# A change to a kernel

A Trainium2 kernel in Tile. Each change is traced through the code before it is run; then its result is given, and at the end why.

## The inputs

From the reference program:

~~~python
D_MODEL = 1024
BATCH = 1
SEQ = 2048
DEPTH = 1
DEC_BATCH = 1
DEC_SEQ = 1024
PAST_LEN = 128
MIX_WIDTH = D_MODEL
FOURIER_WIDTH = MIX_WIDTH // 2
FOURIER_GROUP_DIM = 128
FOURIER_GROUPS = FOURIER_WIDTH // FOURIER_GROUP_DIM
SGU_WIDTH = MIX_WIDTH - FOURIER_WIDTH
SGU_HEAD_DIM = 128
SGU_HEADS = SGU_WIDTH // SGU_HEAD_DIM
CHUNK = 128
IN_COLS = FOURIER_WIDTH + 2 * SGU_WIDTH
D_FF = 2816
CONV_WIDTH = 3
EPS = 1e-6
kernel_name = "fnet_gmlp_hybrid_encoder"
_drawn_inputs = setup_inputs
def setup_inputs(seed: int = 0) -> dict:
    key = jax.random.key(seed)
    ks = jax.random.split(key, 16)
    f32 = jnp.float32
    nrm = lambda k, shp, sc: jax.random.normal(k, shp, f32) * sc
    gain = lambda k, shp: 1.0 + 0.05 * jax.random.normal(k, shp, f32)
    return {
        "x_prompt": jax.random.normal(ks[0], (BATCH, SEQ, D_MODEL), f32),
        "x_sample": jax.random.normal(ks[1], (DEC_BATCH, DEC_SEQ, D_MODEL), f32),
        "pre_mix_norm": gain(ks[2], (DEPTH, D_MODEL)),
        "w_in": nrm(ks[3], (DEPTH, D_MODEL, IN_COLS), D_MODEL ** -0.5),
        "sgu_norm": gain(ks[4], (DEPTH, SGU_HEADS, SGU_HEAD_DIM)),
        "w_spatial": nrm(ks[5], (DEPTH, SGU_HEADS, CHUNK, CHUNK), CHUNK ** -0.5),
        "b_spatial": nrm(ks[6], (DEPTH, SGU_HEADS, CHUNK), 0.02),
        "w_out": nrm(ks[7], (DEPTH, MIX_WIDTH, D_MODEL), MIX_WIDTH ** -0.5),
        "post_mix_norm": gain(ks[8], (DEPTH, D_MODEL)),
        "pre_ffn_norm": gain(ks[9], (DEPTH, D_MODEL)),
        "w_up": nrm(ks[10], (DEPTH, D_MODEL, 2 * D_FF), D_MODEL ** -0.5),
        "conv_w": nrm(ks[11], (DEPTH, CONV_WIDTH, 2 * D_FF), CONV_WIDTH ** -0.5),
        "conv_b": nrm(ks[12], (DEPTH, 2 * D_FF), 0.02),
        "w_down": nrm(ks[13], (DEPTH, D_FF, D_MODEL), D_FF ** -0.5),
        "post_ffn_norm": gain(ks[14], (DEPTH, D_MODEL)),
    }
def setup_inputs(seed=0):
    import zlib
    import numpy as np
    out = dict(_drawn_inputs(seed))
    spreads = {}
    factors = {'b_spatial': 4.877, 'conv_b': 3.523}
    for name, (base, spread) in spreads.items():
        noise = np.random.default_rng([zlib.crc32(name.encode()), seed]).standard_normal(out[name].shape)
        drawn = base * np.exp(spread * noise) if base else spread * noise
        out[name] = __import__('jax').numpy.asarray(drawn.astype(out[name].dtype))
    for name, factor in factors.items():
        out[name] = (out[name] * factor).astype(out[name].dtype)
    return out
~~~

## The kernel

This version passes the check below. Parts that the changes do not touch are left out, as marked.

~~~python
import math
from collections import defaultdict
from contextlib import ExitStack
import numpy as np
import concourse.bass as bass
import concourse.tile as tile
from concourse import mybir
from concourse._compat import with_exitstack
F32 = mybir.dt.float32
F32R = mybir.dt.float32r
I32 = mybir.dt.int32
AF = mybir.ActivationFunctionType
ALU = mybir.AluOpType
D = 1024
FF = 2816
NFT = FF // 128
EPS = 1e-6
NT = 3072
SEQS = (2048, 1024)
TOK0 = (0, 2048)
def _tiles(b, par, kt):
    if b == 0:
        return 4 * par + kt, 8 + 4 * par + kt
    return 16 + 4 * par + kt, 16 + 4 * par + 2 + kt
# ... lines 25 to 31 left out
):
    nc = tc.nc
    U = ctx.enter_context(tc.tile_pool(name="u", bufs=43))
    H = ctx.enter_context(tc.tile_pool(name="h", bufs=14))
    C = ctx.enter_context(tc.tile_pool(name="c", bufs=1))
    S = ctx.enter_context(tc.tile_pool(name="s", bufs=3))
    def unit(name, dt=F32, shape=(128, 1024)):
        return U.tile(list(shape), dt, tag="u", name=name)
    def half(name, dt=F32, shape=(128, 512)):
        return H.tile(list(shape), dt, tag="h", name=name)
    consts = []
    def const(name, src, shape):
        t = C.tile(list(shape), F32, name=name, tag=name)
        consts.append((t, src))
        return t
    def const_load():
        for t, src in consts:
            nc.sync.dma_start(t, src)
        consts.clear()
# ... lines 51 to 66 left out
    power = C.tile([128, 8], F32, name="power")
    nc.gpsimd.memset(power, -0.5)
    class Rsqrt:
        def __init__(self, ss, k, n, name, out=None):
            v = S.tile([128, k], F32, tag=f"nv{k}", name=f"{name}_v")
            self.y = S.tile([128, k], F32, tag=f"ny{k}", name=f"{name}_y") if out is None else out
            nc.gpsimd.tensor_scalar(v, ss, 1.0 / n, EPS, op0=ALU.mult, op1=ALU.add)
            nc.gpsimd.tensor_tensor(self.y, v, power[:, :k], op=ALU.pow)
        def col(self, i):
            return self.y[:, i : i + 1]
    def split(src, h, l, eng=None):
        nc.scalar.copy(h, src)
        (eng or vec).tensor_tensor(l, src, h.bitcast(F32), op=ALU.subtract)
    def split_scaled(src, col, h, l):
        nc.scalar.mul(h, src, col)
        vec.scalar_tensor_tensor(l, src, col, h.bitcast(F32), op0=ALU.mult, op1=ALU.subtract)
    PS = ctx.enter_context(tc.tile_pool(name="ps", bufs=8, space=bass.MemoryType.PSUM))
    def bank(name):
        return PS.tile([128, 512], F32, tag="b", name=name)
    events = defaultdict(list)
    LOAD, PREP, MM, OUT, STORE = range(5)
    def at(slot, order, fn, *args):
        events[slot].append((order, len(events[slot]), fn, args))
    B11, B21, T4, T2, T3, T1, B22 = range(7)
    def right_sums(t1, b11, b12, b21, b22, last=True):
        nc.gpsimd.tensor_tensor(t1, b12, b11, op=ALU.subtract)
        nc.gpsimd.tensor_tensor(b12, b22, b12, op=ALU.subtract)
        nc.gpsimd.tensor_tensor(b11, b12, b11, op=ALU.add)
        if last:
            nc.gpsimd.tensor_tensor(b21, b11, b21, op=ALU.subtract)
    class Stage:
        def __init__(self, name, n, srcs):
            self.name, self.n, self.srcs = name, n, srcs
            self.raw, self.op = {}, [None] * 7
        def load(self, j, parts=(0, 2)):
            for a in parts:
                m = min(2, self.n - a)
                if m > 0:
                    r = unit(f"sr{self.name}{j}{a}", F32, (128, 2, 512))
                    self.srcs(j, a, m, r)
                    self.raw.setdefault(j, []).extend(r[:, i] for i in range(m))
        def prep(self, j, ks=range(4)):
            for k in ks:
                if k >= self.n:
                    return
                r = self.raw[j][k]
                t = unit(f"so{self.name}{j}{k}", F32R, (128, 2, 512))
                nc.scalar.copy(t[:, 0], r)
                eng = vec if k % 2 == 0 or self.name == 'x0' and j in (B11, T2) else nc.gpsimd
                eng.tensor_tensor(t[:, 1], r, t[:, 0].bitcast(F32), op=ALU.subtract)
                self.raw[j][k] = None
                self.op[j] = (self.op[j] or []) + [t]
    class Step:
        POOL = ()
        ORDER = tuple(range(7))
        def __init__(self, stage, nm):
            self.stage, self.nm, self.n = stage, nm, stage.n
            self.w, self.p = {}, {}
        def load(self):
            self.raw = [unit(f"ra{i}{self.nm}", F32, (128, 8, 128))[:, : 2 * self.n] for i in range(2)]
            self.fetch()
        def sums(self):
            n = self.n
            a11, a12 = self.raw[0][:, :n], self.raw[0][:, n:]
            a21, a22 = self.raw[1][:, :n], self.raw[1][:, n:]
            s1, s2, s3, s4 = (half(f"s{i}{self.nm}", F32, (128, 4, 128))[:, :n] for i in range(4))
            nc.gpsimd.tensor_tensor(s1, a21, a22, op=ALU.add)
            nc.gpsimd.tensor_tensor(s2, s1, a11, op=ALU.subtract)
            nc.gpsimd.tensor_tensor(s3, a11, a21, op=ALU.subtract)
            nc.gpsimd.tensor_tensor(s4, a12, s2, op=ALU.subtract)
            self.left = [a11, a12, a22, s2, s3, s1, s4]
        def prep(self, j):
            if j < 3:
                n = self.n
                src = (self.raw[0][:, :n], self.raw[0][:, n:], self.raw[1][:, n:])[j]
            else:
                src = self.left[j]
            t = unit(f"w{j}{self.nm}", F32R, (128, 2, 4, 128))[:, :, : self.n]
            split(src, t[:, 0], t[:, 1], nc.gpsimd if j in self.POOL else None)
            self.w[j] = t
        def mm(self, j):
            ps = self.p[j] = bank(f"p{j}{self.nm}")
            w, op, n = self.w.pop(j), self.stage.op[j], self.n
            for k in range(n):
                for a, b in ((0, 0), (0, 1), (1, 0)):
                    nc.tensor.matmul(
                        ps, lhsT=w[:, a, k], rhs=op[k][:, b], start=k == 0 and a + b == 0, stop=k == n - 1 and a == 1
                    )
# ... lines 155 to 175 left out
        def quads(self, i):
            return (self.c21, self.c22) if i else (self.c11, self.c12)
    def place(s, step, which=None):
        step.s0, step.by = (s, 1) if which is None else (s + which, 2)
    def pos(step, k):
        return step.s0 + min(k, 0) + step.by * min(max(k, 0), 6) + max(k - 6, 0)
    def steps(step, ahead=2):
        at(pos(step, -6), LOAD, step.load)
        at(pos(step, -ahead), PREP - 0.2, step.sums)
        products(step)
    def products(step):
        for i, j in enumerate(step.ORDER):
            at(pos(step, i) - 2, PREP, step.prep, j)
            at(pos(step, i), MM, step.mm, j)
            at(pos(step, i), OUT, step.post, j)
    def turnover(s, stage, order=tuple(range(7)), lead=6, span=10):
        for n in range(28):
            j, k = order[n // 4], n % 4
            d = s - lead + n * span // 28
            if k % 2 == 0:
                at(d - 3, LOAD, stage.load, j, (k,))
            at(d, PREP + 0.1, stage.prep, j, (k,))
    rd = const("rd", rdft, [128, 128])
# ... lines 199 to 201 left out
    rall = C.tile([128, 24], F32, name="rall")
# ... lines 203 to 205 left out
    def wft_load(q):
        wft.append(unit(f"wft{q}", F32, (128, 4, 256)))
        nc.sync.dma_start(wft[q], wfT[:, :, q * 256 : q * 256 + 256])
    def ws_load():
        raws["ws"] = half("wsr", F32, (128, 4, 128))
        nc.sync.dma_start(raws["ws"], wsT)
        nc.sync.dma_start(gsg, g_sgu)
    def ws_split():
        split(raws.pop("ws"), wsh, wsl)
# ... lines 215 to 230 left out
    def wf_store():
        for e in range(2):
            for i in range(4):
                nc.sync.dma_start(wf_d[e, i], wf[e][i].bitcast(F32).rearrange("p k n -> p (k n)"))
    def wf_reload(i):
        for e in range(2):
            wf[e][i] = unit(f"wg{e}{i}", F32R, (128, 2, 512))
            nc.sync.dma_start(wf[e][i].bitcast(F32).rearrange("p k n -> p (k n)"), wf_d[e, i])
    stats = {}
    class Stat:
        def __init__(self, pr):
            self.pr, self.xc = pr, []
            stats[pr] = self
        def load(self):
            for j in range(2):
                t = unit(f"xc{self.pr}{j}")
                nc.sync.dma_start(t, xc[2 * self.pr + j])
                self.xc.append(t)
        def scale(self):
            pr = self.pr
            ss = S.tile([128, 2], F32, tag="ss1", name=f"ss1_{pr}")
            for j in range(2):
                nc.scalar.activation(self.xc[j], self.xc[j], AF.Square, accum_out=ss[:, j : j + 1])
            self.ss = ss
        def root(self):
            pr = self.pr
            self.r = Rsqrt(self.ss, 2, D, f"r1_{pr}", out=rall[:, 2 * pr : 2 * pr + 2])
    class Fourier:
        def __init__(self, n):
            self.n = n
        def load(self):
            self.xr = unit(f"xT{self.n}")
            nc.sync.dma_start(self.xr, xT[self.n])
        def prep(self):
            self.h, self.l = unit(f"xh{self.n}", F32R), unit(f"xl{self.n}", F32R)
            split(self.xr, self.h, self.l)
        def mm(self, ks=range(8)):
            if ks[0] == 0:
                self.pz = bank(f"pz{self.n}")
            for k in ks:
                xs = slice(k * 128, (k + 1) * 128)
                for a, e in ((self.h, 0), (self.h, 1), (self.l, 0)):
                    nc.tensor.matmul(
                        self.pz, lhsT=a[:, xs], rhs=wf[e][k // 2][:, k % 2],
                        start=k == 0 and a is self.h and e == 0, stop=k == 7 and a is self.l,
                    )
        def out(self):
            self.zt = half(f"z{self.n}")
            vec.tensor_scalar(self.zt, self.pz, stats[self.n // 2].r.col(self.n % 2), None, op0=ALU.mult)
        def store(self):
            nc.sync.dma_start(z_d[self.n], self.zt)
    class Heads(Stage):
        def load(self, q):
            a, b = q % 2, q // 2
            ts = [unit(f"wr{q}{i}", F32, (128, 2, 512)) for i in range(2)]
            for i, t in enumerate(ts):
                k = 4 * a + 2 * i
                nc.sync.dma_start(t, wuv[k : k + 2, :, 1 - b].rearrange("k p n -> p k n"))
            raws["uv", q] = ts
        def scale(self, q):
            for k in range(4):
                t = raws["uv", q][k // 2][:, k % 2]
                vec.tensor_scalar(t, t, gpre[:, 4 * (q % 2) + k : 4 * (q % 2) + k + 1], None, op0=ALU.mult)
        def sums(self, i):
            b11, b21, b12, b22 = (raws["uv", q][i] for q in range(4))
            t1 = unit(f"wt1{i}", F32, (128, 2, 512))
            right_sums(t1, b11, b12, b21, b22)
            for j, t in ((T4, b21), (T2, b11), (T3, b12), (T1, t1), (B22, b22)):
                self.raw.setdefault(j, []).extend([t[:, 0], t[:, 1]])
        def prep_first(self, j):
            q = (B11, B21).index(j)
            self.raw[j] = [t[:, e] for t in raws["uv", q] for e in range(2)]
            self.prep(j)
    class Gate(Step):
        def __init__(self, stage, pr):
            super().__init__(stage, f"g{pr}")
            self.pr = pr
        def fetch(self):
            for i in range(2):
                nc.sync.dma_start(self.raw[i].rearrange("p k n -> p (k n)"), xT[2 * self.pr + i])
# ... lines 311 to 329 left out
        def gelu(self, t, j):
            nc.scalar.activation(t[:, j], t[:, j], AF.Gelu_apprx_tanh, scale=stats[self.pr].r.col(j))
        def vout(self, j):
            if j == 0:
                self.vs = S.tile([128, 8], F32, tag="vs", name=f"vs{self.nm}")
            self.gelu(self.v2, j)
            sq = half(f"sq{self.nm}{j}")
            for hd in range(4):
                cs = slice(hd * 128, (hd + 1) * 128)
                nc.scalar.activation(
                    sq[:, cs], self.v2[:, j, cs], AF.Square, accum_out=self.vs[:, 4 * j + hd : 4 * j + hd + 1]
                )
        def uout(self, j):
            self.gelu(self.u2, j)
        def vscale(self):
            self.rv = Rsqrt(self.vs, 8, 128, f"rv{self.nm}")
        def vnorm(self, j):
            v2 = self.v2
            for hd in range(4):
                cs = slice(hd * 128, (hd + 1) * 128)
                vec.scalar_tensor_tensor(
                    v2[:, j, cs], v2[:, j, cs], self.rv.col(4 * j + hd), gsg[:, cs], op0=ALU.mult, op1=ALU.mult
                )
        def vsplit(self):
            self.vh = unit(f"vh{self.nm}", F32R, (128, 2, 512))
            self.vl = unit(f"vl{self.nm}", F32R, (128, 2, 512))
            split(self.v2, self.vh, self.vl)
        def spatial(self):
            self.sv = []
            for hp in range(2):
# ... lines 360 to 367 left out
                self.sv.append(sv)
        def gate(self):
            for hd in range(4):
                cs = slice(hd * 128, (hd + 1) * 128)
                e = hd % 2
                vec.scalar_tensor_tensor(
                    self.u2[:, :, cs],
                    self.sv[hd // 2][:, e * 256 : (e + 1) * 256].rearrange("p (j c) -> p j c", j=2),
                    bsp[:, hd : hd + 1], self.u2[:, :, cs], op0=ALU.add, op1=ALU.mult,
                )
        def turn(self):
            pr = self.pr
            self.b = 0 if pr < 8 else 1
            self.q4 = SEQS[self.b] // 4
            self.p0 = 128 * (pr if self.b == 0 else pr - 8)
            self.mir = self.p0 >= self.q4
            self.pt = []
            for j in range(2):
                pt = bank(f"pt{self.nm}{j}")
                for hd in range(4):
                    o = pt[:, hd * 128 : (hd + 1) * 128]
                    i = self.u2[:, j, hd * 128 : (hd + 1) * 128]
                    if self.mir:
                        nc.tensor.matmul(o, lhsT=i, rhs=jt, start=True, stop=True)
                    else:
                        nc.tensor.transpose(o, i, idt)
                self.pt.append(pt)
        def turned(self):
            self.gT = unit(f"gT{self.nm}", F32, (128, 4, 2, 128))
            for j in range(2):
                off = 64 * ((1 - j) if self.mir else j)
                vec.tensor_copy(
                    self.gT[:, :, :, off : off + 64],
                    self.pt[j].rearrange("p (h e c) -> p h e c", h=4, e=2),
                )
        def gstore(self):
            t0, p0, q4, gT = TOK0[self.b], self.p0, self.q4, self.gT
            if not self.mir:
                nc.sync.dma_start(gT_d[:, :, t0 + p0 : t0 + p0 + 128], gT[:, :, 0])
                nc.sync.dma_start(gT_d[:, :, t0 + 512 + p0 : t0 + 512 + p0 + 128], gT[:, :, 1])
                return
            me = t0 + (1024 if self.b == 0 else 256)
            jo = 2 * q4 - 1 - p0 - 127
            nc.sync.dma_start(gT_d[:, :, me + 512 + jo : me + 512 + jo + 128], gT[:, :, 1])
            if p0 == q4:
                nc.sync.dma_start(gT_d[:, :, me + jo + 1 : me + jo + 128], gT[:, :, 0, 0:127])
                nc.sync.dma_start(gT_d[:, :, me : me + 1], gT[:, :, 0, 127:128])
            else:
                nc.sync.dma_start(gT_d[:, :, me + jo + 1 : me + jo + 129], gT[:, :, 0])
    NB = 12
    SB, SA = NB, NB + 7 * 12
    fourier = [Fourier(n) for n in range(24)]
    for pr in range(12):
        Stat(pr)
    heads = Heads("g", 4, None)
    def begin():
        for i in (-1, 0):
            nc.sync.dma_start(*consts.pop(i))
        wft_load(0)
        fourier[0].load()
        for q in range(1, 4):
            wft_load(q)
        fourier[1].load()
        stats[0].load()
        const_load()
        fourier[0].prep()
        for k in range(9):
            if k < 8:
                fold(k)
            if k > 0:
                fourier[0].mm([k - 1])
            if k == 5:
                fourier[1].prep()
        stats[0].scale()
        stats[0].root()
    def fourier_events(s, f):
        if s > 1:
            at(s - 2, LOAD if s > 2 else MM + 0.1, f.load)
        if s > 0:
            if s > 1:
                at(s - 1, PREP, f.prep)
            at(s, MM, f.mm)
        at(s, OUT, f.out)
        at(s + 3, STORE, f.store)
    at(0, MM, begin)
    for n in range(24):
        fourier_events(n if n < NB else SA + n - NB, fourier[n])
    for pr in range(12):
        if 0 < 2 * pr < NB:
            at(2 * pr - 2, LOAD if pr > 1 else MM + 0.1, stats[pr].load)
            at(2 * pr - 1, PREP + 0.3, stats[pr].scale)
            at(2 * pr - 1, OUT + 0.5, stats[pr].root)
    at(10, STORE, wf_store)
    for q, s in enumerate((1, 2, 3, 4)):
        at(s, LOAD + 0.5, heads.load, q)
        at(s + 2, PREP + 0.5, heads.scale, q)
    at(4, PREP + 0.6, heads.prep_first, B11)
    at(5, OUT + 0.6, heads.prep_first, B21)
    at(7, PREP + 0.5, heads.sums, 0)
    at(8, PREP + 0.5, heads.sums, 1)
    for j, s in ((T4, 9), (T2, 10), (T3, 11), (T1, 12), (B22, 13)):
        at(s, PREP + 0.6, heads.prep, j)
    at(7, LOAD + 0.5, ws_load)
    at(9, PREP + 0.5, ws_split)
    for i in range(4):
        at(SA - 6 + i, LOAD, wf_reload, i)
    for pr in range(12):
        s = SB + 7 * pr
        g = Gate(heads, pr)
        place(s, g)
        steps(g)
        if 2 * pr >= NB:
            at(s - 5, LOAD, stats[pr].load)
            at(s - 3, OUT + 0.5, stats[pr].scale)
            at(s - 2, OUT + 0.5, stats[pr].root)
        at(s + 1, OUT + 0.2, g.vout, 0)
        at(s + 5, OUT + 0.2, g.vout, 1)
        at(s + 7, OUT + 0.6, g.vscale)
        at(s + 6, OUT + 0.3, g.uout, 1)
        at(s + 7, OUT + 0.3, g.uout, 0)
        at(s + 8, OUT + 0.5, g.vnorm, 0)
        at(s + 8, OUT + 0.5, g.vnorm, 1)
        at(s + 10, PREP + 0.5, g.vsplit)
        at(s + 13, MM + 0.5, g.spatial)
        at(s + 13, OUT + 0.5, g.gate)
        at(s + 15, MM + 0.5, g.turn)
        at(s + 15, OUT + 0.5, g.turned)
        at(s + 16, STORE, g.gstore)
    gpm = None
    pmt = C.tile([128, 2], F32R, name="pmt")
    WP, WQ, WG, W4 = [], [], [], []
    def pm_load():
        nonlocal gpm
        gpm = unit("gpm")
        nc.sync.dma_start(gpm, g_pm)
        pmr = S.tile([128, 2], F32, tag="pmr", bufs=1, name="pmr")
        nc.sync.dma_start(pmr, pm)
        vec.tensor_copy(pmt, pmr)
    def wg_load(i):
        raws["g", i] = unit(f"wgr{i}")
        nc.sync.dma_start(raws["g", i], wg[i])
    def wg_split(i):
        h, l = unit(f"wgh{i}", F32R), unit(f"wgl{i}", F32R)
        split(raws.pop(("g", i)), h, l)
        WG.append((h, l, 128))
    def wf_load(key, i, s1, s2):
        n = s1.shape[0]
        a, b = unit(f"w{key}a{i}"), unit(f"w{key}b{i}")
        nc.sync.dma_start(a[:n], s1)
        nc.sync.dma_start(b[:n], s2)
        raws[key, i] = (a, b, n)
    def wf_split(key, i, op, to):
        a, b, n = raws.pop((key, i))
        nc.gpsimd.tensor_tensor(a[:n], a[:n], b[:n], op=op)
        h, l = unit(f"w{key}h{i}", F32R), unit(f"w{key}l{i}", F32R)
        split(a[:n], h[:n], l[:n])
        to.append((h, l, n))
    def w4_load():
        a, b = unit("w4a"), unit("w4b")
        for q in range(3):
            nc.sync.dma_start(a[32 * q : 32 * q + 32], w14)
            nc.sync.dma_start(b[32 * q : 32 * q + 32], w24)
        raws["4"] = (a, b)
    def w4_split():
        a, b = raws.pop("4")
        nc.gpsimd.tensor_tensor(a[:96], a[:96], b[:96], op=ALU.add)
        h = unit("w4h", F32R)
        nc.scalar.copy(h[:96], a[:96])
        vec.tensor_sub(h[64:96], a[64:96], h[64:96].bitcast(F32))
        W4.append(h)
    def product(o0, o1, aparts, wparts, first=True, last=True):
        n_last = len(aparts) - 1
        for i, ((ah, al), (w_h, w_l, n)) in enumerate(zip(aparts, wparts)):
            for a, w, st, sp in (
                (ah, w_h, first and i == 0, False), (ah, w_l, False, False), (al, w_h, False, last and i == n_last)
            ):
                for c, o in ((0, o0), (1, o1)):
                    nc.tensor.matmul(o, lhsT=a, rhs=w[:n, c * 512 : (c + 1) * 512], start=st, stop=sp)
    OFFS = (0, 128, 260, 384)
    p4z = [C.tile([128, 96], F32, name=f"p4z{i}") for i in range(2)]
    for t in p4z:
        vec.memset(t, 0.0)
    GROUPS = [(0, 3), (6, 4), (14, 4)]
    KPAIRS = [(k0 + i, k0 + n + i) for k0, n in GROUPS for i in range(n)]
    def wd_load(i):
        ka, kb = KPAIRS[i]
        bs = [half(f"wd{i}{q}") for q in range(4)]
        for q in range(4):
            c = (q % 2) * 512
            nc.sync.dma_start(bs[q], wd[(ka, kb)[q // 2], :, c : c + 512])
        raws["wd", i] = bs
    def wd_sums(i):
        t1 = half(f"wt{i}")
        bs = raws["wd", i]
        right_sums(t1, *bs)
        bs.append(t1)
    def wd_store(i):
        b11, b12, b21, _, t1 = raws.pop(("wd", i))
        for q, t in enumerate((t1, b11, b12, b21)):
            nc.sync.dma_start(wo_d[q, i], t)
    for i in range(NFT // 2):
        at(SB + 7 * i + 1, LOAD, wd_load, i)
        at(SB + 7 * i + 3, PREP, wd_sums, i)
        at(SB + 7 * i + 7, STORE, wd_store, i)
    class Side:
        def __init__(self, b, par):
            self.b, self.par, self.n = b, par, SEQS[b] // 256
            self.zz, self.hl = {}, {}
        def load(self, st):
            zz = unit(f"zz{self.b}{self.par}{st}", F32, (128, 2, 512))
            c0 = (0, 16)[self.b] + st
            nc.sync.dma_start(zz[:, 0], z_d[c0])
            nc.sync.dma_start(zz[:, 1], z_d[c0 + self.n])
            self.zz[st] = zz
        def prep(self, sts):
            for st in sts:
                zz = self.zz[st]
                vec.tensor_tensor(zz[:, 0], zz[:, 0], zz[:, 1], op=(ALU.add, ALU.subtract)[self.par])
            for st in sts:
                hl = unit(f"ehl{self.b}{self.par}{st}", F32R, (128, 2, 512))
                split(self.zz.pop(st)[:, 0], hl[:, 0], hl[:, 1])
                self.hl[st] = (hl[:, 0], hl[:, 1])
    class Mix:
        def __init__(self, i, side, kt):
            self.i, self.side, self.kt = i, side, kt
            self.b, self.par, self.n = side.b, side.par, side.n
            self.nm = f"{self.b}{self.par}{kt}"
            self.tiles = _tiles(self.b, self.par, kt)
            self.special = self.par == 0 and kt == 0
            self.raw, self.th, self.tl = {}, {}, {}
            self.g, self.xr, self.e, self.t1 = {}, {}, {}, {}
        def tload(self, cs):
            t = unit(f"tr{self.nm}{cs}", F32, (128, 8, 128))[:, : self.n]
            nc.sync.dma_start(t, (tab0, tab1)[self.b][cs, self.par, self.kt])
            self.raw[cs] = t
        def tprep(self, cs):
            self.th[cs] = unit(f"th{self.nm}{cs}", F32R, (128, 8, 128))[:, : self.n]
            self.tl[cs] = unit(f"tl{self.nm}{cs}", F32R, (128, 8, 128))[:, : self.n]
            split(self.raw.pop(cs), self.th[cs], self.tl[cs])
        def dft(self):
            pq = bank(f"pq{self.nm}")
            for cs, (c0, c1) in enumerate(((0, 260), (260, 512))):
                for st in range(self.n):
                    h, l = self.side.hl[st]
                    for w, e, a, z in (
                        (self.th[cs], h, st == 0, False),
                        (self.th[cs], l, False, False),
                        (self.tl[cs], h, False, st == self.n - 1),
                    ):
                        nc.tensor.matmul(pq[:, c0:c1], lhsT=w[:, st], rhs=e[:, c0:c1], start=a, stop=z)
            self.pq = pq
        def dft_out(self):
            self.pqs = half(f"pqs{self.nm}")
            nc.scalar.copy(self.pqs, self.pq)
            self.p4 = p4z[self.i % 2]
            vec.tensor_copy(
                self.p4.rearrange("p (q c) -> p q c", q=3)[:, :, 0:4],
                self.pq[:, 256:260].unsqueeze(1).broadcast_to([128, 3, 4]),
            )
        def turn(self):
            self.pT, self.pT4 = bank(f"pT{self.nm}"), bank(f"pT4{self.nm}")
            for q, o in enumerate(OFFS):
                nc.tensor.transpose(self.pT[:, q * 128 : (q + 1) * 128], self.pqs[:, o : o + 128], idt)
            nc.tensor.transpose(self.pT4[:96, 0:128], self.p4, idt)
        def turned(self):
            ph, pl = half(f"ph{self.nm}", F32R), half(f"pl{self.nm}", F32R)
            pT = self.pT
            split(pT, ph, pl)
            q4 = S.tile([96, 128], F32R, tag="q4", bufs=2, name=f"q4{self.nm}")
            nc.scalar.copy(q4, self.pT4[:96, 0:128])
            vec.tensor_sub(q4[32:64], self.pT4[32:64, 0:128], q4[32:64].bitcast(F32))
            cut = [(ph[:, q * 128 : (q + 1) * 128], pl[:, q * 128 : (q + 1) * 128]) for q in range(4)]
            self.P, self.Q = cut[:2], cut[2:]
            self.q4 = q4
        def even(self):
            self.x = [bank(f"x{c}{self.nm}") for c in range(2)]
            product(*self.x, self.P, WP, last=False)
            for c in range(2):
                nc.tensor.matmul(
                    self.x[c], lhsT=self.q4, rhs=W4[0][:96, c * 512 : (c + 1) * 512], start=False, stop=True
                )
        def even_out(self):
            self.es = unit(f"es{self.nm}", F32, (128, 2, 512))
            for c in range(2):
                nc.scalar.copy(self.es[:, c], self.x[c])
        def odd(self):
            self.o = [bank(f"o{c}{self.nm}") for c in range(2)]
            product(*self.o, self.Q, WQ)
        def odd_out(self):
            os = unit(f"os{self.nm}", F32, (128, 2, 512))
            self.ds = unit(f"ds{self.nm}", F32, (128, 2, 512))
            for c in range(2):
                nc.scalar.copy(os[:, c], self.o[c])
            nc.gpsimd.tensor_tensor(self.ds, self.es, os, op=ALU.add)
            nc.gpsimd.tensor_tensor(self.es, self.es, os, op=ALU.subtract)
            if self.special:
                for c in range(2):
                    vec.tensor_copy(self.es[0:1, c], self.mid[c][0:1])
        def centre(self):
            psp = self.psp = bank(f"psp{self.nm}")
            for st in range(self.n):
                for e in range(2):
                    nc.tensor.matmul(
                        psp[:2, 0:260], lhsT=pmt, rhs=self.side.hl[st][e][:, 0:260],
                        start=st == 0 and e == 0, stop=st == self.n - 1 and e == 1,
                    )
        def centre_out(self):
            sc = 1.0 / math.sqrt(SEQS[self.b])
            row = self.row = S.tile([2, 352], F32, tag="row", bufs=1, name=f"row{self.nm}")
            nc.gpsimd.memset(row, 0.0)
            nc.scalar.mul(row[:, 0:256], self.psp[:2, 0:256], sc)
            for q in range(3):
                nc.scalar.mul(row[:, 256 + 32 * q : 260 + 32 * q], self.psp[:2, 256:260], sc)
        def centre_turn(self):
            pst = self.pst = bank(f"pst{self.nm}")
            for q, (o, w) in enumerate(((0, 128), (128, 128), (256, 96))):
                nc.tensor.transpose(pst[:w, 2 * q : 2 * q + 2], self.row[:, o : o + w], idt[:2, :2])
        def centre_turned(self):
            nm, pst = self.nm, self.pst
            h = S.tile([128, 4], F32R, tag="sph", bufs=1, name=f"sph{nm}")
            l = S.tile([128, 4], F32R, tag="spl", bufs=1, name=f"spl{nm}")
            q4 = S.tile([96, 2], F32R, tag="sq4", bufs=1, name=f"sq4{nm}")
            split(pst[:, 0:4], h, l)
            nc.scalar.copy(q4, pst[:96, 4:6])
            vec.tensor_sub(q4[32:64], pst[32:64, 4:6], q4[32:64].bitcast(F32))
            self.sp = (h, l, q4)
        def centre_mm(self):
            h, l, q4 = self.sp
            self.mid = [bank(f"mid{c}{self.nm}") for c in range(2)]
            mid = [m[:2] for m in self.mid]
            product(*mid, [(h[:, 2 * q : 2 * q + 2], l[:, 2 * q : 2 * q + 2]) for q in range(2)], WP, last=False)
            for c in range(2):
                nc.tensor.matmul(mid[c], lhsT=q4, rhs=W4[0][:96, c * 512 : (c + 1) * 512], start=False, stop=True)
        def load(self):
            for i in range(2):
                t = self.tiles[i]
                gr = half(f"gr{self.nm}{i}", F32, (128, 4, 128))
                nc.sync.dma_start(gr, gT_d[:, :, t * 128 : (t + 1) * 128])
                self.g[i] = gr
        def xload(self):
            for i in range(2):
                xr = unit(f"xr{self.nm}{i}")
                nc.sync.dma_start(xr, x_po[self.tiles[i]])
                self.xr[i] = xr
        def gprep(self, i):
            gh = half(f"gh{self.nm}{i}", F32R, (128, 4, 128))
            gl = half(f"gl{self.nm}{i}", F32R, (128, 4, 128))
            split(self.g[i], gh, gl)
            self.g[i] = [(gh[:, h], gl[:, h]) for h in range(4)]
        def direct(self):
            self.m = [bank(f"d{c}{self.nm}") for c in range(2)]
            product(*self.m, self.g[0], WG)
        def direct_out(self):
            for c in range(2):
                vec.tensor_add(self.ds[:, c], self.ds[:, c], self.m[c])
        def mirrored(self):
            self.m = [bank(f"m{c}{self.nm}") for c in range(2)]
            product(*self.m, self.g[1], WG)
        def mirrored_out(self):
            for c in range(2):
                vec.tensor_add(self.es[:, c], self.es[:, c], self.m[c])
        def norm(self):
            nm = self.nm
            ss = S.tile([128, 2], F32, tag="ss2", name=f"ss2{nm}")
            scr = unit(f"scr{nm}", F32, (128, 2, 512))
            self.x1 = [self.ds.rearrange("p c n -> p (c n)"), self.es.rearrange("p c n -> p (c n)")]
            scr = scr.rearrange("p c n -> p (c n)")
            for i in (1, 0):
                nc.scalar.activation(scr, self.x1[i], AF.Square, accum_out=ss[:, i : i + 1])
            self.ss2 = ss
        def rs2(self):
            self.r2 = Rsqrt(self.ss2, 2, D, f"r2{self.nm}")
        def residual(self):
            for i in (1, 0):
                m = self.x1[i]
                vec.scalar_tensor_tensor(m, m, self.r2.col(i), gpm, op0=ALU.mult, op1=ALU.mult)
                nc.gpsimd.tensor_tensor(m, m, self.xr[i], op=ALU.add)
        def squares(self):
            ss3 = self.ss3 = S.tile([128, 2], F32, tag="ss3", name=f"ss3{self.nm}")
            for i in (1, 0):
                nc.scalar.activation(self.xr[i], self.x1[i], AF.Square, accum_out=ss3[:, i : i + 1])
        def rs3(self):
            self.r3 = Rsqrt(self.ss3, 2, D, f"r3{self.nm}")
        def norm2(self):
            for i in (1, 0):
                nc.scalar.mul(self.xr[i], self.x1[i], self.r3.col(i))
        def xagain(self, i):
            self.xr[i] = unit(f"xa{self.nm}{i}")
            nc.sync.dma_start(self.xr[i], x1_d[self.tiles[i]])
        def squares_again(self, i):
            ss3 = self.ss3 = S.tile([128, 2], F32, tag="ss3", name=f"ss3{self.nm}{i}")
            for c in range(2):
                sq = half(f"sqa{self.nm}{i}{c}")
                nc.scalar.activation(
                    sq, self.xr[i][:, c * 512 : c * 512 + 512], AF.Square, accum_out=ss3[:, c : c + 1]
                )
        def rs_again(self, i):
            vec.tensor_add(self.ss3[:, 0:1], self.ss3[:, 0:1], self.ss3[:, 1:2])
            self.r3 = Rsqrt(self.ss3[:, 0:1], 1, D, f"r3{self.nm}{i}")
        def norm_again(self, i):
            nc.scalar.mul(self.xr[i], self.xr[i], self.r3.col(0))
        def x1store(self):
            for j in range(2):
                nc.sync.dma_start(x1_d[self.tiles[j]], self.x1[j])
        def hturn(self, j):
# ... lines 773 to 785 left out
            self.xr[j] = hT
        def place(self, j, op):
            t = self.tiles[j]
            return xo_d[t // 8, op, :, :, (t % 4) * 128 : (t % 4) * 128 + 128]
        def hstore(self, j):
            if self.par == 0:
                nc.sync.dma_start(self.place(j, B11), self.xr[j][:, 0:4])
                nc.sync.dma_start(self.place(j, B21), self.xr[j][:, 4:8])
            else:
                nc.sync.dma_start(self.place(j, B22), self.xr[j][:, 4:8])
        def eload(self, j):
            e = unit(f"he{self.nm}{j}", F32, (128, 8, 128))
            nc.sync.dma_start(e[:, 0:4], self.place(j, B11))
            nc.sync.dma_start(e[:, 4:8], self.place(j, B21))
            self.e[j] = e
        def sums(self, j):
            t1 = half(f"t1{self.nm}{j}", F32, (128, 4, 128))
            e, o = self.e[j], self.xr[j]
            right_sums(t1, e[:, 0:4], o[:, 0:4], e[:, 4:8], o[:, 4:8], False)
            self.t1[j] = t1
        def sums_last(self, j):
            e = self.e[j]
            vec.tensor_sub(e[:, 4:8], e[:, 0:4], e[:, 4:8])
        def tstore(self, j):
            e, o = self.e[j], self.xr[j]
            for op, src in ((T1, self.t1[j]), (T3, o[:, 0:4]), (T2, e[:, 0:4]), (T4, e[:, 4:8])):
                nc.sync.dma_start(self.place(j, op), src)
    B1 = SA + 24 - NB + 2
    sides = {(b, par): Side(b, par) for b in range(2) for par in range(2)}
    mixes = []
    for (b, par), side in sides.items():
# ... lines 817 to 820 left out
        for k, sts in enumerate(parts):
            for st in sts:
                at(s0 - 6 + k, LOAD, side.load, st)
            at(s0 - 5 + k, PREP - 0.5, side.prep, sts)
    w14 = w1p[256:288]
    w24 = w2p[256:288]
    at(B1 - 10, LOAD, pm_load)
    for i in range(2):
        at(B1 - 8 + i, LOAD, wf_load, "p", i, w1p[i * 128 : i * 128 + 128], w2p[i * 128 : i * 128 + 128])
        at(B1 - 8 + i, PREP, wf_split, "p", i, ALU.add, WP)
        at(B1 - 8 + i, LOAD, wf_load, "q", i, w2q[i * 128 : i * 128 + 128], w1q[i * 128 : i * 128 + 128])
        at(B1 - 8 + i, PREP, wf_split, "q", i, ALU.subtract, WQ)
    at(B1 - 8, LOAD, w4_load)
    at(B1 - 4, PREP, w4_split)
    for i in range(4):
        at(B1 - 3 + i // 2, LOAD, wg_load, i)
        at(B1, PREP, wg_split, i)
    def together(*fns):
        for f in fns:
            f()
    LATE = B1 + 83
    for i, m in enumerate(mixes):
        s = B1 + 4 * i
        for cs in range(2):
            at(s - 6 + cs, LOAD, m.tload, cs)
            at(s - 4 + cs, PREP, m.tprep, cs)
        at(s - 2, MM, m.dft)
        at(s - 2, OUT, m.dft_out)
        at(s - 1, MM, m.turn)
        at(s - 1, OUT, m.turned)
        at(s - 3, LOAD, m.load)
        at(s - 1, OUT - 0.5, m.gprep, 1)
        at(s, MM, m.even)
        at(s, OUT, m.even_out)
        if m.special:
            at(s - 2, MM, m.centre)
            at(s - 2, OUT, m.centre_out)
            at(s - 1, MM, m.centre_turn)
            at(s - 1, OUT, m.centre_turned)
            at(s, MM, m.centre_mm)
        at(s + 1, LOAD, m.xload)
        at(s + 1, PREP, m.mirrored)
        at(s + 1, PREP - 0.5, m.odd)
        at(s + 1, OUT, m.odd_out)
        at(s + 1, PREP, m.gprep, 0)
        at(s + 2, OUT + 0.5, m.mirrored_out)
        at(s + 3, MM - 0.5, m.direct)
        at(s + 3, MM, m.direct_out)
        at(s + 3 + 4 * (i == 11), OUT + 0.7, m.norm)
        at(s + 4 + 6 * (i == 11), PREP - 0.1, m.rs2)
        at(s + 4 + 6 * (i == 11), OUT + 0.5, m.residual)
        at(s + 7 + 6 * (i == 11), STORE, m.x1store)
        if i < 10:
            at(s + 5, OUT + 0.5, m.squares)
# ... lines 875 to 877 left out
        else:
            t = (LATE + 56 * (i - 10), LATE + 28 + 56 * (i - 10))
            for j in range(2):
                at(t[j] - 9, LOAD, m.xagain, j)
                at(t[j] - 6, OUT + 0.5, m.squares_again, j)
                at(t[j] - 5, OUT + 0.5, m.rs_again, j)
                at(t[j] - 2, PREP, m.norm_again, j)
        for j in range(2):
            at(t[j], OUT + 0.5, m.hturn, j)
            at(t[j] + 2, STORE, m.hstore, j)
            if m.par == 1:
                at(t[j] + (2 if i < 10 else 7), LOAD, m.eload, j)
                at(t[j] + (3 + j if i < 10 else 8), OUT + 0.8, m.sums, j)
                at(t[j] + (5 + j if i < 10 else 10), PREP + 0.8, m.sums_last, j)
                at(t[j] + (6 + j if i < 10 else 11), STORE, m.tstore, j)
    halo = C.tile([128, 2 * NFT], F32, name="halo")
    part = C.tile([128, 2 * NFT], F32, name="part")
    fix = C.tile([128, 2 * NFT], F32, name="fix")
    class Up(Step):
        POOL = (4,)
        ORDER = (B11, T2, T3, T1, T4, B22, B21)
        def __init__(self, stage, blk, ft):
            super().__init__(stage, f"u{blk}_{ft}")
            self.blk, self.ft, self.t, self.src = blk, ft, {}, {}
        def fetch(self):
            for i in range(2):
                nc.sync.dma_start(self.raw[i].rearrange("p k n -> p (k n)"), w_up[i * NFT + self.ft])
        def sstore(self):
            for j in range(3, 7):
                nc.sync.dma_start(ws_d[self.ft, j - 3], self.left[j].rearrange("p k n -> p (k n)"))
        def load_left(self, j):
            t = self.src[j] = half(f"a{j}{self.nm}", F32, (128, 4, 128))
            c = 512 * (j > 0)
            src = w_up[(j == 2) * NFT + self.ft, :, c : c + 512] if j < 3 else ws_d[self.ft, j - 3]
            nc.sync.dma_start(t.rearrange("p k n -> p (k n)"), src)
        def prep(self, j):
            if self.blk == 0:
                return super().prep(j)
            t = unit(f"w{j}{self.nm}", F32R, (128, 2, 4, 128))
            split(self.src.pop(j), t[:, 0], t[:, 1], nc.gpsimd if j in self.POOL else None)
            self.w[j] = t
        def post(self, j):
            p = self.p
            if j == B11:
                self.u = half(f"u{self.nm}")
                nc.scalar.copy(self.u, p[j])
            elif j == T2:
                self.v = half(f"v{self.nm}")
                vec.tensor_add(self.v, self.u, p[j])
            elif j == T3:
                self.r = half(f"r{self.nm}")
                vec.tensor_add(self.r, self.v, p[j])
            elif j == T1:
                self.c22 = p[j]
                vec.tensor_add(self.v, self.v, p[j])
                vec.tensor_add(p[j], self.r, p[j])
            elif j == T4:
                self.c21 = p[j]
                vec.tensor_sub(p[j], self.r, p[j])
            elif j == B22:
                self.c12 = p[j]
                vec.tensor_add(p[j], self.v, p[j])
# ... lines 940 to 942 left out
        def centre(self, gu):
            ti = gu * NFT + self.ft
            t = self.t[gu] = unit(f"t{gu}{self.nm}", F32, (128, 2, 512))
            for i, p in enumerate(self.quads(gu)):
                nc.scalar.activation(t[:, i], p, AF.Identity, bias=cbt[:, ti : ti + 1], scale=cwt[:, ti, 1:2])
                if self.blk == 0 and i == 1:
                    nc.scalar.copy(halo[:, ti : ti + 1], p[:, 511:512])
        def taps(self, gu, which):
# ... lines 951 to 955 left out
            def add(d, a, w):
                vec.scalar_tensor_tensor(d, a, w, d, op0=ALU.mult, op1=ALU.add)
# ... lines 958 to 982 left out
            else:
# ... lines 984 to 987 left out
                add(to[:, 511:512], e[:, 256:257], w0)
        def gate(self):
            ga = self.t[0]
            nc.scalar.activation(ga, ga, AF.Gelu_apprx_tanh)
            nc.gpsimd.tensor_tensor(ga, ga, self.t[1], op=ALU.mult)
        def store(self):
            c0 = self.blk * 1024
            nc.sync.dma_start(g_d[:, self.ft, c0 : c0 + 1024], self.t[0].rearrange("p c n -> p (c n)"))
    def last_token():
        nc.scalar.activation(fix[:, 0:NFT], fix[:, 0:NFT], AF.Gelu_apprx_tanh)
        vec.tensor_mul(fix[:, 0:NFT], fix[:, 0:NFT], fix[:, NFT : 2 * NFT])
    def last_token_store():
        nc.sync.dma_start(g_d[:, :, 1023], fix[:, 0:NFT])
    s = B1 + 4 * len(mixes)
    for blk in range(3):
        def x_src(j, a, m, dst, blk=blk):
            nc.sync.dma_start(dst[:, :m], xo_d[blk, j, :, a : a + m])
# ... lines 1005 to 1007 left out
        else:
            for i, j in enumerate(Up.ORDER):
                d = s + max(2 * i - 3, -2)
                at(d - 1 - (i > 0), LOAD, stage.load, j)
                at(d, PREP - 0.3, stage.prep, j)
        for ft in range(NFT):
            u = Up(stage, blk, ft)
            pair = ft < 2 or ft > NFT - 3
            place(s - 7 * (ft % 2) if pair else s, u, ft % 2 if pair else None)
            first = blk == 0 and ft < 2
            if first:
                u.POOL = ()
                at(u.s0 - 2, LOAD, u.load)
                at(u.s0 - 2, PREP - 0.2, u.sums)
                products(u)
            elif blk == 0:
                steps(u, 3)
            else:
                for i, j in enumerate(u.ORDER):
                    at(pos(u, i) - 5, LOAD, u.load_left, j)
                products(u)
            if blk == 0:
                at(u.s0 + (4 if pair else 2), STORE, u.sstore)
            at(pos(u, 4), OUT + 0.1, u.centre, 1)
            at(pos(u, 4) + 1, OUT + 0.2, u.taps, 1, 0)
# ... lines 1033 to 1035 left out
            at(pos(u, 8), OUT + 0.6, u.taps, 0, 1)
            at(pos(u, 10), OUT + 0.3, u.gate)
            at(pos(u, 12), STORE, u.store)
            s += 7
        if blk == 1:
            at(s + 5, OUT + 0.5, last_token)
            at(s + 6, STORE, last_token_store)
    gpo = None
    def po_load():
        nonlocal gpo
        gpo = unit("gpo")
        nc.sync.dma_start(gpo, g_po)
    class Down(Step):
        def __init__(self, stage, q, tp):
            super().__init__(stage, f"d{q}_{tp}")
            self.q, self.tp = q, tp
            self.k0 = GROUPS[q][0]
            self.closing = q == 2 and tp > 9
        def fetch(self):
            for i in range(2):
                t = 2 * self.tp + i
                nc.sync.dma_start(
                    self.raw[i], g_d[:, self.k0 : self.k0 + 2 * self.n, t * 128 : (t + 1) * 128]
                )
        def cstore(self, i, h):
            nc.sync.dma_start(c_d[2 * self.tp + i, :, h], getattr(self, f"c{i + 1}{h + 1}"))
        def cload(self):
            self.c = []
            for i in range(2):
                c = unit(f"c{i}{self.nm}", F32, (128, 2, 512))
                nc.sync.dma_start(c, c_d[2 * self.tp + i])
                self.c.append(c)
        def cadd(self, i):
            for h in range(2):
                eng = vec if i == 0 and self.q == 2 else nc.gpsimd
                eng.tensor_tensor(self.c[i][:, h], self.c[i][:, h], self.quads(i)[h], op=ALU.add)
# ... lines 1072 to 1096 left out
        def cstore2(self, i):
            nc.sync.dma_start(c_d[2 * self.tp + i], self.c[i])
        def squares(self):
            ss = self.ss = S.tile([128, 2], F32, tag="ss4", name=f"ss4{self.nm}")
            self.x1 = [unit(f"x1{i}{self.nm}", F32, (128, 2, 512)) for i in range(2)]
            for i in (1, 0):
                nc.scalar.activation(self.x1[i], self.c[i], AF.Square, accum_out=ss[:, i : i + 1])
        def xload(self):
            for i in (1, 0):
                nc.sync.dma_start(self.x1[i].rearrange("p c n -> p (c n)"), x1_d[2 * self.tp + i])
        def scale(self):
            self.r = Rsqrt(self.ss, 2, D, f"r4{self.nm}")
        def closing_load(self):
            self.sq = [half(f"sq{i}{self.nm}") for i in range(2)]
            self.x1 = [unit(f"x1{i}{self.nm}", F32, (128, 2, 512)) for i in range(2)]
            self.ss = S.tile([128, 4], F32, tag="ssl", bufs=1, name="ssl")
            self.xload()
        def square(self, i, h):
            c, one = self.c[i][:, h], slice(2 * h + i, 2 * h + i + 1)
            nc.scalar.activation(self.sq[h], c, AF.Square, accum_out=self.ss[:, one])
            nc.gpsimd.tensor_tensor(c, c, gpo[:, h * 512 : h * 512 + 512], op=ALU.mult)
# ... lines 1118 to 1129 left out
        def yout(self, i):
            cf = self.c[i].rearrange("p c n -> p (c n)")
            vec.scalar_tensor_tensor(cf, cf, self.r.col(i), gpo, op0=ALU.mult, op1=ALU.mult)
            nc.gpsimd.tensor_tensor(self.c[i], self.c[i], self.x1[i], op=ALU.add)
        def ystore(self, i):
            nc.sync.dma_start(y[2 * self.tp + i], self.c[i].rearrange("p c n -> p (c n)"))
    for q in range(3):
        def w_src(j, a, m, dst, q=q):
            k0, n = GROUPS[q]
            kk = KPAIRS.index((k0, k0 + n)) + a
            if j in (B11, B21, B22):
                k = k0 + a + (0 if j == B11 else n)
                c = 512 if j == B22 else 0
                src = wd[k : k + m, :, c : c + 512]
            else:
                src = wo_d[(T1, T2, T3, T4).index(j), kk : kk + m]
            nc.sync.dma_start(dst[:, :m], src.rearrange("k p n -> p k n"))
        stage = Stage(f"w{q}", GROUPS[q][1], w_src)
        turnover(s, stage, range(7), 12, 22)
        if q == 2:
            at(s - 2, LOAD, po_load)
        for tp in range(12):
            d = Down(stage, q, tp)
            pair = tp < 2 or tp > 9 and q < 2
            place(s - 7 * (tp % 2) if pair else s, d, tp % 2 if pair else None)
            steps(d, -1 if pair else 2)
            s += 7
            if q == 0:
                at(pos(d, 2), STORE, d.cstore, 0, 0)
                at(pos(d, 6), STORE, d.cstore, 1, 0)
                at(pos(d, 6), STORE, d.cstore, 1, 1)
                at(pos(d, 7), STORE, d.cstore, 0, 1)
                continue
            at(pos(d, 0 if d.closing else 3), LOAD, d.cload)
            if not d.closing:
                at(pos(d, 6), OUT + 0.2, d.cadd, 1)
                at(pos(d, 7), OUT + 0.2, d.cadd, 0)
            if q == 1:
                at(pos(d, 8), STORE, d.cstore2, 1)
                at(pos(d, 9), STORE, d.cstore2, 0)
            elif tp == 11:
                at(pos(d, 1), LOAD, d.closing_load)
                at(pos(d, 2), OUT + 0.1, d.square, 0, 0)
                at(pos(d, 4), OUT + 0.1, d.square, 1, 0)
# ... lines 1174 to 1176 left out
            else:
                e = 3 if d.closing else 0
                at(pos(d, 10 - e), MM, d.squares)
                at(pos(d, 11 - e), LOAD, d.xload)
                at(pos(d, 11 - e), PREP + 0.5, d.scale)
                at(pos(d, 12 - e), PREP + 0.5, d.yout, 1)
                at(pos(d, 14 - e), OUT + 0.3, d.yout, 0)
                at(pos(d, 14 - e), STORE, d.ystore, 1)
                at(pos(d, 15 - e), STORE, d.ystore, 0)
    with tc.manual_schedule():
        for slot in sorted(events):
            for _, _, fn, args in sorted(events[slot], key=lambda e: e[:2]):
                fn(*args)
def _po(s):
    q = s // 4
    m = np.arange(q)
    em = s - 2 * m
    em[0] = s // 2
    ed, od, om = 2 * m, 2 * m + 1, s - 1 - 2 * m
    return [ed, od, em, om] if s == 2048 else [ed, em, od, om]
_PO = np.concatenate([np.concatenate(_po(2048)), 2048 + np.concatenate(_po(1024))])
_SLOT = np.concatenate([np.arange(0, 128, 2), np.arange(1, 128, 2)])
def _tables(s):
    st = s // 256
    pos = (128 * np.arange(st)[:, None] + _SLOT[None, :]).reshape(-1)
    out = np.empty((2, 2, s // 512, 128, st, 128), np.float32)
    for par in range(2):
        for kt in range(s // 512):
            k1 = 2 * (128 * kt + np.arange(128)) + par
            ang = 2 * np.pi * ((pos[:, None] * k1[None, :]) % s) / s
            for cs, f in enumerate((np.cos, np.sin)):
                v = f(ang) / np.sqrt(s)
                out[cs, par, kt] = v.reshape(st, 128, 128).transpose(1, 0, 2)
    return out
# ... lines 1211 to 1238 left out
    def qrows(w):
        w = w.reshape(252, D)
        return np.concatenate([w[:128], pad(4), w[128:]])
# ... lines 1242 to 1265 left out
_NAMES = [
# ... lines 1267 to 1270 left out
def kernel(**inputs):
# ... lines 1272 to 1276 left out
    args = [
        nc.dram_tensor(n, arrays[n].shape, mybir.dt.from_np(arrays[n].dtype), kind="ExternalInput").ap()
        for n in _NAMES
    ]
    y = nc.dram_tensor("y", (24, 128, D), F32, kind="ExternalOutput").ap()
# ... lines 1282 to 1289 left out
~~~

## The check

Each version is built for the chip and then run in the instruction-level simulator with its race detector on. The run must end, and the outputs must be finite and agree with the reference within bounds. A version can fail by a data race, a semaphore race, a deadlock, NaN or inf, wrong values, a read of memory that it has not written, or a refusal by the build. The simulator fills memory that was never written with NaN and refuses most reads of bytes that still belong to an earlier tile. Tile gives a tile its slot at its first write; tiles of one tag take their slots in the order in which the code first writes them, while other ready work may be reordered; a deadlock over slots is found when the kernel is built. The race detector takes semaphore waits and drains, with what follows from them, as order. Queue order serves between TensorE's matmuls and transposes, except in the row-tile case below; on another engine it does not order a compute instruction's write after an earlier compute instruction's read, whatever the distance. It also counts as data races, when nothing orders them, two engines on one PSUM bank and 32-partition quadrant, reads included; two matmuls from different row tiles of one tiling mode into one bank and quadrant; and two Pool instructions in which different Q7 cores both read or both write the same 16 partitions, the cores being counted from each operand's start partition. A wait on an engine's compute instruction covers its earlier compute instructions. Most reads of SBUF or PSUM bytes last written under another tensor's name are refused, padding included.

## Change 1, to the kernel above

~~~diff
--- before.py
+++ after.py
@@ -465,7 +465,7 @@
     at(5, OUT + 0.6, heads.prep_first, B21)
     at(7, PREP + 0.5, heads.sums, 0)
     at(8, PREP + 0.5, heads.sums, 1)
-    for j, s in ((T4, 9), (T2, 10), (T3, 11), (T1, 12), (B22, 13)):
+    for j, s in ((T4, 10), (T2, 12), (T3, 14), (T1, 16), (B22, 18)):
         at(s, PREP + 0.6, heads.prep, j)
     at(7, LOAD + 0.5, ws_load)
     at(9, PREP + 0.5, ws_split)
@@ -474,25 +474,25 @@
     for pr in range(12):
         s = SB + 7 * pr
         g = Gate(heads, pr)
-        place(s, g)
-        steps(g)
+        place(*((SB, g, pr) if pr < 2 else (s, g)))
+        steps(g, 0 if pr < 2 else 2)
         if 2 * pr >= NB:
             at(s - 5, LOAD, stats[pr].load)
             at(s - 3, OUT + 0.5, stats[pr].scale)
             at(s - 2, OUT + 0.5, stats[pr].root)
-        at(s + 1, OUT + 0.2, g.vout, 0)
-        at(s + 5, OUT + 0.2, g.vout, 1)
-        at(s + 7, OUT + 0.6, g.vscale)
-        at(s + 6, OUT + 0.3, g.uout, 1)
-        at(s + 7, OUT + 0.3, g.uout, 0)
-        at(s + 8, OUT + 0.5, g.vnorm, 0)
-        at(s + 8, OUT + 0.5, g.vnorm, 1)
-        at(s + 10, PREP + 0.5, g.vsplit)
-        at(s + 13, MM + 0.5, g.spatial)
-        at(s + 13, OUT + 0.5, g.gate)
-        at(s + 15, MM + 0.5, g.turn)
-        at(s + 15, OUT + 0.5, g.turned)
-        at(s + 16, STORE, g.gstore)
+        at(pos(g, 1), OUT + 0.2, g.vout, 0)
+        at(pos(g, 5), OUT + 0.2, g.vout, 1)
+        at(pos(g, 7), OUT + 0.6, g.vscale)
+        at(pos(g, 6), OUT + 0.3, g.uout, 1)
+        at(pos(g, 7), OUT + 0.3, g.uout, 0)
+        at(pos(g, 8), OUT + 0.5, g.vnorm, 0)
+        at(pos(g, 8), OUT + 0.5, g.vnorm, 1)
+        at(pos(g, 10), PREP + 0.5, g.vsplit)
+        at(pos(g, 13), MM + 0.5, g.spatial)
+        at(pos(g, 13), OUT + 0.5, g.gate)
+        at(pos(g, 15), MM + 0.5, g.turn)
+        at(pos(g, 15), OUT + 0.5, g.turned)
+        at(pos(g, 16), STORE, g.gstore)
     gpm = None
     pmt = C.tile([128, 2], F32R, name="pmt")
     WP, WQ, WG, W4 = [], [], [], []
@@ -566,9 +566,9 @@
         for q, t in enumerate((t1, b11, b12, b21)):
             nc.sync.dma_start(wo_d[q, i], t)
     for i in range(NFT // 2):
-        at(SB + 7 * i + 1, LOAD, wd_load, i)
-        at(SB + 7 * i + 3, PREP, wd_sums, i)
-        at(SB + 7 * i + 7, STORE, wd_store, i)
+        at(SB + 7 * i + 9, LOAD, wd_load, i)
+        at(SB + 7 * i + 11, PREP, wd_sums, i)
+        at(SB + 7 * i + 15, STORE, wd_store, i)
     class Side:
         def __init__(self, b, par):
             self.b, self.par, self.n = b, par, SEQS[b] // 256
~~~

### Trace

1. The diff, hunk by hunk.
 - `heads.prep` slots: T4, T2, T3, T1, B22 move from 9..13 to 10, 12, 14, 16, 18. It touches the heads' `raw` and `op` tiles (tag `u`, 43 slots).
 - Gates 0 and 1 are placed as an interleaved pair at SB = 12 with stride 2, and their `sums` go to `pos(g, 0)`. It touches `ra*`, `w*`, `v2`/`u2` (tag `u`), `s1..s4` and `sq` (tag `h`, 14 slots), `vs` (3 slots), and PSUM tag `b` (8).
 - All later gate events go through `pos`.
 - `wd_load`, `wd_sums`, `wd_store` move 8 slots later. It touches tag `h` and `wo_d`.

2. Does `pos` keep gates 2..11 unchanged? `place(s, g)` gives s0 = s, by = 1, so `pos` is s + min(k,6) + max(k-6,0) = s + k for positive k and s - 6 for the load. Every rewritten event lands where it was. For gate 0, s0 = 12 and by = 2: products run at 12, 14, ..., 24; then pos 7 = 25, 8 = 26, 10 = 28, 13 = 31, 15 = 33, 16 = 34. Gate 1 is one slot later throughout. Gate 2 has s = 26, directly after gate 1's last product at 25.

3. Are left operands ready? Gate 0 loads at 6 and gate 1 at 7. `prep` runs at `pos(step, i) - 2`: slots 10, 12, 14 for j = 0, 1, 2, which read `self.raw` directly and need no sums. j = 3 is prepared at 16 and reads `self.left`, set by `sums` at slot 12, PREP - 0.2. Gate 1 has sums at 13 and first use at 17. An order override for Gate could stand in lines 311 to 329, which are left out; `vout, 0` after the second product and the heads' preparation sequence agree with the printed default. Under that order the sums come first.

4. Are the right operands ready? `heads.sums` at 7 and 8 fills `raw` for T4, T2, T3, T1, B22. They are prepared at 10, 12, 14, 16, 18, while gate 0 multiplies by them at 16, 18, 20, 22, 24. The last trip is B22: prepared at 18, read at 24 and 25. B11 and B21 are prepared at 4 and 5, before the in-place `right_sums`, as before. Nothing rewrites the raw tiles between 8 and 18.

5. Are statistics ready for gate 1's earlier start? `stats[1].load` is at 0, scale and root at 1; `g.vout` of gate 1 is at 15. Gate 0's root is in `begin`. The guard `2 * pr >= NB` starts at pr = 6, so the retained `s` in the stats events concerns no paired gate.

6. Can tag `u` overflow 43 early? Heads' raw is 8 tiles plus two `wt1`; the first two ops take 8; `wf` takes 8 until Fourier 11 at slot 11.
 - Slot 9: Fourier peak 6, stats 2, wf 8, raw 10, ops 8, ra 4: 38.
 - Slot 10, T4 prep: Fourier 4, wf 8, raw 10, ops 12, ra 4, w 1, `wsp` 1: 40; raw then falls to 8.
 - Slot 11: Fourier 2, wf 8, raw 8, ops 12, ra 4, w 2, `wsp` 1: 37.
 - Slot 14: raw 6, ops 20, ra 4, w 4, v2 1, `wsp` 1: 36.
 - Slot 18: raw 2, ops 28, w 4, v2 2, `wsp` 1: 37. The pair's `ra` tiles were last read at 14 and 15.

7. Does it overflow where the pair's tails crowd together? Gate 0 splits v at 28, gate 1 at 29, and their spatial products come at 31 and 32. At slot 29 there are 28 ops; `wsp` 1; gate 0's u2, vh, vl 3; gate 1's v2, u2, vh, vl 4; gate 2's v2 1; gate 2's w 3; gate 3's ra (loaded at 27) 2. That is 42 of 43. At 30, v2 of gate 1 is gone: 41. At 31 gate 3's w0 replaces one of gate 2's: 41. At 33, with gate 0's gT, gate 1's u2, gate 2's v2 and u2, w 3, ra 2 and `wsp` 1, it is 38. No stats tile is loaded here. The passing code already meets 41 by the same count: at s + 10, 28 + 4 + 2 + 3 + 2 plus a stats pair of 2. Part of `post` is left out, so one more tile held there cannot be excluded; the printed tiles fit.

8. Tag `h`, 14 slots. In slot 13 the two sets `s1..s4` make 8, z10 and z11 make 10, leaving four for `post` temporaries; in 14, z11 and one `sq` give 10. The sets drain at 16, 18, 20, 22 and 17, 19, 21, 23. `wd_load` of block 0 at 21 adds 4 when three s tiles remain: 7. At 23 `wt` makes five wd tiles, but b22 is dead after `right_sums`, so four remain to the store at 27. Gate 2's sums at 24 find 4 + 4 = 8 plus late temporaries. Without the shift, `wd_load` would fall at 13 beside both s sets; the shift is what prevents that.

9. Is the shifted wd cadence safe in a middle trip and the last? For a steady gate at s, load is at s + 2, sums at s + 4, store at s + 8. At s + 5 the next gate's four s tiles meet four wd tiles and one sq: 9 plus temporaries. The next load at s + 9 follows the store at s + 8. The last trip, i = 10, loads at 91, sums at 93, stores at 97. Fourier's z tiles return at 96, the mixes' halves at 107, and `wo_d` is read only by the Down stage. Both space and data order hold.

10. PSUM tag `b`, 8 banks: two interleaved gates share the banks with no Fourier product after slot 11. How long `post` keeps a bank is left out. `gelu` works on v2 and u2, tiles separate from the product banks; three or four banks per gate fit in 8. Spatial pairs come at 31 and 32 and are consumed in their own slots by `gate`; turns at 33 and 34 likewise by `turned`. No two tails need four banks in one slot.

11. Small tiles: `vs` of gates 0 and 1 are allocated at 14 and 15 and read by `vscale` at 25 and 26; gate 2 takes the third at 27. In each gate `vscale` follows `vout, 1` (pos 5), `vnorm` follows at pos 8, and `vsplit` at pos 10. The instance fields of the two gates are separate.

12. Races: no new instruction form, operand or engine appears; only positions move. Tile derives the semaphores from the new order, so the same dependencies, bank sharing between engines included, get waits, apart from those between TensorE's own matmuls and transposes, which keep queue order. A slot wait would hang only if its release were written later, and steps 6 to 9 find enough slots for the printed tiles.

13. Forecast: a pass. The riskiest place is tag `u` at slot 29, 42 of 43, closed by `bufs=43` together with the removal of `ra` and `wf` by then. The remaining doubt is a deadlock over slots through tiles or banks held in the unseen part of `post`.

Verdict before the run: it passes the check (chance of passing: 83 in 100).

### Result

The version passed the check. It also gave the right result on a Trainium2 chip.

## Why change 1 passed

A near version deadlocked:

~~~text
DeadlockException: Deadlock detected!
Tile ug1_841 (needed by I-842, InstTensorCopy from kernel.py::315) is waiting for a slot of tag 'h' of pool 'h' (bufs=14); all of that tag's slots are held by gsg_90, s0g0_770, s0g1_817, s1g0_771, s1g1_818, s2g0_772, s2g1_819, s3g0_773, s3g1_820, ug0_806, wd00_809, wd01_810, wd02_811, wd03_812.
If the tiles on a line above must be live at the same time, raise bufs= for their tag or give some of them another tag.
  line 1282, in kernel: with tile.TileContext(nc) as tc:
~~~

From that version to this one:

~~~diff
--- before.py
+++ after.py
@@ -567,7 +567,7 @@
             nc.sync.dma_start(wo_d[q, i], t)
     for i in range(NFT // 2):
-        at(SB + 7 * i + 1, LOAD, wd_load, i)
-        at(SB + 7 * i + 3, PREP, wd_sums, i)
-        at(SB + 7 * i + 7, STORE, wd_store, i)
+        at(SB + 7 * i + 9, LOAD, wd_load, i)
+        at(SB + 7 * i + 11, PREP, wd_sums, i)
+        at(SB + 7 * i + 15, STORE, wd_store, i)
     class Side:
         def __init__(self, b, par):
~~~

The place that decides it is tag `h`, `bufs=14`, at slot 13. The message shows that `gsg` holds one of those slots. Pairing gates 0 and 1 puts their `sums` at 12 and 13, so `s1` to `s4` are live for both gates: 8 tiles, released only as `prep` reads them at 16 to 23. By the trace's Fourier count `z10` and `z11` can still be live; with `ug0` and `ug1` that makes 1 + 8 + 2 + 2 = 13.

What keeps it right is `at(SB + 7 * i + 9, LOAD, wd_load, i)`: block 0 loads at 21, when three s tiles remain.

The near version differs only in the three wd lines. Its `SB + 7 * i + 1` loads at 13, ahead of gate 1's sums. Its message lists exactly that: `gsg`, eight s tiles, `ug0` and `wd00` to `wd03`, 1 + 8 + 1 + 4 = 14, with `ug1` waiting. The wd tiles go free only after `wd_sums` at 15 or `wd_store` at 19, and the s tiles after preparation at 16 or later, all written after `ug1`. The rule comes from the message and the check's statement: a tile takes its slot at first write, in code order within a tag.

The trace in hindsight. The forecast was right. Step 8 decided it: without the shift `wd_load` "would fall at 13 beside both s sets", which is where the near version deadlocked.

Its counts leave out `gsg`. For slot 13, "z10 and z11 make 10, leaving four" should be 11, leaving three. For slot 14, "give 10" should be 11 with the same tiles. At 21 "7" is 8; at 24 "4 + 4 = 8" is 9; step 9's "9 plus temporaries" is 10. The allocation of `gsg` is not printed; the message gives its tag. Step 6 counts `w` 4 at slots 14 and 18, where the printed positions give 3; this errs on the safe side. No conclusion changes.

Steps 3, 7 and 10 rested partly on unprinted Gate lines: the product order, extra `u` tiles and how long `post` keeps banks. The pass settles that these allow a build and a correct run.

To carry over. When two steps of a schedule are interleaved, recount each shared tag at the slot where both sets of temporaries are live, including tiles held for long, and check whether unrelated loads into that tag fall in the same slots.
